# A change to a kernel

A Trainium2 kernel in raw Bass for eight cores. Each change is traced through the code before it is run; then its result is given, and at the end why.

## The inputs

From the reference program:

~~~python
D_MODEL = 1024
BATCH = 4
SEQ = 4096
DEPTH = 1
MEM_LEN = 256
D_MIX = D_MODEL
D_DIFF = D_MIX // 2
D_HGRN = D_MIX // 4
D_XMEM = D_MIX // 4
H_DIFF = 4
DH_DIFF = D_DIFF // (2 * H_DIFF)
H_HGRN = 4
DK_HGRN = D_HGRN // H_HGRN
H_XMEM = 4
DH_XMEM = D_XMEM // H_XMEM
D_IN_PROJ = 3 * D_DIFF + 5 * D_HGRN + D_XMEM
Q_BLOCK = 128
HGRN_CHUNK = 16
N_EXPERTS = 32
TOP_K = 4
D_EXPERT = D_MODEL
SWIGLU_ALPHA = 1.702
SWIGLU_LIMIT = 7.0
MOE_BLOCK = 256
NORM_EPS = 1e-5
def setup_inputs(seed: int = 0) -> dict:
    key = jax.random.key(seed)
    ks = jax.random.split(key, 24)
    nrm = lambda k, shape, sc: jax.random.normal(k, shape, jnp.float32) * sc
    beta = (8.0 * DEPTH) ** -0.25
    L = DEPTH
    return {
        "x": nrm(ks[0], (BATCH, SEQ, D_MODEL), 1.0),
        "mem": nrm(ks[1], (BATCH, MEM_LEN, D_MODEL), 1.0),
        "w_in": nrm(ks[2], (L, D_MODEL, D_IN_PROJ), D_MODEL ** -0.5),
        "lam_q1": nrm(ks[3], (L, DH_DIFF), 0.1),
        "lam_k1": nrm(ks[4], (L, DH_DIFF), 0.1),
        "lam_q2": nrm(ks[5], (L, DH_DIFF), 0.1),
        "lam_k2": nrm(ks[6], (L, DH_DIFF), 0.1),
        "diff_norm_w": 1.0 + nrm(ks[7], (L, 2 * DH_DIFF), 0.01),
        "hgrn_lb_fwd": nrm(ks[8], (L + 1, D_HGRN), 1.0),
        "hgrn_lb_bwd": nrm(ks[9], (L + 1, D_HGRN), 1.0),
        "hgrn_norm_w": 1.0 + nrm(ks[10], (L, D_HGRN), 0.01),
        "w_mem_kv": nrm(ks[11], (L, D_MODEL, 2 * D_XMEM), D_MODEL ** -0.5),
        "w_o": nrm(ks[12], (L, D_MIX, D_MODEL), D_MIX ** -0.5 * beta),
        "ln1_g": 1.0 + nrm(ks[13], (L, D_MODEL), 0.01),
        "ln1_b": nrm(ks[14], (L, D_MODEL), 0.01),
        "router_w": nrm(ks[15], (L, D_MODEL, N_EXPERTS), D_MODEL ** -0.5),
        "router_b": nrm(ks[16], (L, N_EXPERTS), 0.01),
        "w_gate_up": nrm(ks[17], (L, N_EXPERTS, D_MODEL, 2 * D_EXPERT), D_MODEL ** -0.5),
        "b_gate_up": nrm(ks[18], (L, N_EXPERTS, 2 * D_EXPERT), 0.01),
        "w_down": nrm(ks[19], (L, N_EXPERTS, D_EXPERT, D_MODEL), D_EXPERT ** -0.5 * beta),
        "b_down": nrm(ks[20], (L, N_EXPERTS, D_MODEL), 0.01),
        "ln2_g": 1.0 + nrm(ks[21], (L, D_MODEL), 0.01),
        "ln2_b": nrm(ks[22], (L, D_MODEL), 0.01),
    }
~~~

## The kernel

This version passes the check below. Parts that the changes do not touch are left out, as marked.

~~~python
import numpy as np
import concourse.bass as bass
import concourse.mybir as mybir
from concourse.bass_utils import run_bass_kernel_spmd
F32 = mybir.dt.float32
BF16 = mybir.dt.bfloat16
I32 = mybir.dt.int32
ALU = mybir.AluOpType
AF = mybir.ActivationFunctionType
AX = mybir.AxisListType
NCORES = 8
CAP = 384
NEXP = 32
# ... lines 14 to 18 left out
class Sig:
# ... lines 20 to 22 left out
        self.known = table.setdefault(name, {})
        self.final = bool(self.known)
    def up(self, key, by=1):
        self.n += by
        self.known[key] = self.n
        return self.sem, by
    def of(self, key):
        return self.sem, (self.known[key] if self.final else 1)
class Mem:
    def __init__(self, nc, base=16512, limit=229376 - 256):
        self.nc, self.at, self.limit, self.n = nc, base, limit, 0
    def new(self, name, shape, dtype):
        self.at = (self.at + 63) // 64 * 64
        size = int(np.prod(shape[1:])) * SIZE[dtype]
        assert self.at + size <= self.limit, f"SBUF overflow at {name}: {self.at + size}"
        self.n += 1
        t = self.nc.alloc_sbuf_tensor_at(f"{name}_{self.n}", list(shape), dtype, offset=self.at)
        self.at += size
        return t.ap()
def bc(ap, axis, shape):
    return ap.unsqueeze(axis).broadcast_to(list(shape))
class K:
    pass
def declare(nc):
    k = K()
    def din(name, shape, dt=F32):
        return nc.dram_tensor(name, list(shape), dt, kind="ExternalInput").ap()
# ... lines 50 to 64 left out
    k.w_gu = din("w_gu", [NEXP, 1024, 2048])
    k.b_gu = din("b_gu", [128, NEXP * 16])
    k.w_dn = din("w_dn", [NEXP, 1024, 1024])
    k.b_dn = din("b_dn", [NEXP, 1024])
    k.cst = din("cst", [128, 1024])
    k.augk_d = din("augk", [4, 8192])
# ... lines 71 to 78 stand in the diff
    return k
def stage_hgrn(nc, k, A, T):
    B0, B1, B2, B3, B4, B5, B6, B7 = k.B
    B2b = B2.bitcast(BF16)
    cst_f = k.cst_f
    MA, MB = cst_f[:, 0:128], cst_f[:, 128:256]
    ident_b = k.cst_b[:, 512:640]
# ... lines 86 to 94 left out
    gate = A.new("gate", [128, 2, 2048], BF16)
# ... lines 96 to 103 left out
    at = [A.new(f"at{i}", [128, 2, 32], F32) for i in range(2)]
# ... lines 105 to 114 left out
    def sig(name):
        return Sig(nc, "h_" + name, T)
# ... lines 117 to 120 left out
    vz, vg, vkt, vv, vq, vs, vA, vo, vfin = (sig(n) for n in ("vz", "vg", "vkt", "vv", "vq", "vs", "vA", "vo", "vfin"))
# ... lines 122 to 135 left out
    def left(n):
        s, kind, hp, _ = proj[n]
# ... lines 138 to 142 left out
    with nc.Block() as block:
        @block.sync
        def _(sp):
            sp.dma_start(out=k.cst_f, in_=k.cst).then_inc(*d_cst.up(0, 16))
            sp.dma_start(out=lb.rearrange("p r h -> p (r h)"), in_=k.lbp).then_inc(*d_lb.up(0, 16))
            sp.dma_start(out=hnw_t, in_=k.hnw).then_inc(*d_hnw.up(0, 16))
        @block.gpsimd
        def _(pool):
# ... lines 151 to 156 left out
            pool.dma_start(out=k.cst_b, in_=k.cst).then_inc(*d_cstb.up(0, 16))
# ... lines 158 to 168 left out
        def _(pe):
            def project(s, kinds):
                t = steps[s][0]
                xb = xTb[t % 2]
                for n, (ps, kind, hp, col) in enumerate(proj):
                    if ps != s or kind not in kinds:
                        continue
                    bk = (B0, B1)[n % 2]
# ... lines 177 to 187 left out
                    else:
# ... lines 189 to 191 left out
                        i.then_inc(*pp.up((s, kind, hp)))
# ... lines 193 to 224 left out
            def scores(s, half):
# ... lines 226 to 243 left out
                i.then_inc(*pA.up((s, half)))
# ... lines 245 to 289 left out
            pe.wait_ge(*vz.of("o1"))
            for r in range(8):
# ... lines 292 to 294 left out
                pe.matmul((B0, B1)[r % 2], lhsT=ones2, rhs=fin_sq[r % 2], start=True, stop=True).then_inc(*pn.up(r))
        @block.scalar
        def _(act):
            act.wait_ge(*vz.of("sub"))
            act.activation(out=lb[:, 0:4:2, :], in_=lb[:, 0:4:2, :], func=AF.Exp).then_inc(*ag.up("lb"))
            def out_copy(s, hp):
# ... lines 301 to 304 left out
                act.activation(out=oacc[:, hp, t0:t0 + 512], in_=B3, func=AF.Copy).then_inc(*ao.up((s, hp)))
            def decays(s, hp):
# ... lines 307 to 309 left out
                else:
                    act.wait_ge(*vz.of("ab"))
# ... lines 312 to 314 left out
                act.activation(out=Ab[:, :, 1:33], in_=bc(a, 1, [128, 64, 32]), func=AF.Copy).then_inc(*aab.up((s, hp)))
            def chunk_copy(s, hp):
# ... lines 317 to 319 left out
                for r in range(4):
                    c0 = 1 + 8 * r if fwd(s) else 25 - 8 * r
                    act.activation(out=Ub[hp][:, :, c0:c0 + 8], in_=(B4, B5, B6, B7)[r].rearrange("p (d n) -> p d n", n=8),
                                   func=AF.Copy).then_inc(*au.up((s, hp, r)))
            def states_out(s, hp):
# ... lines 325 to 329 left out
                act.activation(out=flat(Sb[hp]), in_=flat(Sc[hp]), func=AF.Copy).then_inc(*asb.up((s, hp)))
            def gate_a(s):
                t = steps[s][0]
                if s:
                    act.wait_ge(*vg.of((s - 1, "kk")))
                    if own(s - 1) and fwd(s - 1):
                        act.wait_ge(*aq.of((s - 1, "gate")))
                        act.wait_ge(*vq.of((s - 1, "q")))
                if fwd(s):
                    for hp in range(2):
                        act.wait_ge(*pp.of((s, "f", hp)))
                        act.activation(out=X[:, hp, :], in_=bank_of(s, "f", hp), func=AF.Exp).then_inc(*ag.up((s, "e", hp)))
                else:
                    if s == 8:
                        act.wait_ge(*vq.of((7, "b", 1)))
                    act.activation(out=X, in_=st_hfB[:, :, (t - 4) * 512:(t - 3) * 512], func=AF.Exp).then_inc(*ag.up((s, "e", 1)))
                act.wait_ge(*ag.of((s, "e", 1)))
                act.activation(out=X, in_=X, func=AF.Ln, bias=1.0).then_inc(*ag.up((s, "l")))
                act.wait_ge(*ag.of((s, "l")))
                act.activation(out=X, in_=X, func=AF.Exp, scale=-1.0).then_inc(*ag.up((s, "s")))
# ... lines 350 to 616 left out
def stage_kv(nc, k, A, T):
    B0, B1, B2, B3, B4, B5, B6, B7 = k.B
# ... lines 619 to 635 left out
    def sig(name):
        return Sig(nc, "k_" + name, T)
# ... lines 638 to 646 left out
    with nc.Block() as block:
# ... lines 648 to 668 left out
        def _(sp):
            sp.dma_start(out=lamraw, in_=k.lamv.unsqueeze(0).broadcast_to([128, 4, 64])).then_inc(*d_lam.up(0, 16))
            sp.dma_start(out=dnw_t, in_=k.dnw.broadcast_to([128, 128])).then_inc(*d_dnw.up(0, 16))
        @block.tensor
        def _(pe):
            pe.wait_ge(*k.d_wA.of(7))
            for tt in range(8):
                xb = xTa[tt % 2]
                pe.wait_ge(*d_x[tt % 2].of(tt))
                for g, (gt, kind, idx, col) in enumerate(groups):
                    if gt != tt:
                        continue
                    bk = fm_banks[g % 4]
# ... lines 682 to 686 left out
                for j in range(4):
                    t = tt * 4 + j
                    bk = tm_banks[t % 4]
# ... lines 690 to 709 left out
        def _(act):
            act.wait_ge(*vl.of("r1"))
            act.activation(out=lam_t[:, 1:3], in_=lam_t[:, 1:3], func=AF.Exp).then_inc(*al.up(0))
            for g, (tt, kind, idx, col) in enumerate(groups):
# ... lines 714 to 721 left out
                act.activation(out=out, in_=fm_banks[g % 4], func=AF.Copy).then_inc(*afm.up(g))
            for cc in range(2):
                act.wait_ge(*pm.of(("k", cc)))
                act.activation(out=k.mkT[:, cc, :], in_=fm_banks[(NG + cc) % 4][:, 0:256], func=AF.Copy).then_inc(*am.up(("k", cc)))
        @block.vector
        def _(v):
            v.wait_ge(*d_lam.of(0))
            v.tensor_tensor(out=lamtmp[:, 0, :], in0=lamraw[:, 0, :], in1=lamraw[:, 1, :], op=ALU.mult).then_inc(*vl.up("m0"))
            v.tensor_tensor(out=lamtmp[:, 1, :], in0=lamraw[:, 2, :], in1=lamraw[:, 3, :], op=ALU.mult).then_inc(*vl.up("m1"))
            v.wait_ge(*vl.of("m1"))
            v.reduce_sum(out=lam_t[:, 1:2], in_=lamtmp[:, 0, :], axis=AX.X).then_inc(*vl.up("r0"))
            v.reduce_sum(out=lam_t[:, 2:3], in_=lamtmp[:, 1, :], axis=AX.X).then_inc(*vl.up("r1"))
            v.memset(k.Vx[:, :, :, 128:129], 1.0).then_inc(*vc.up("vx"))
            v.memset(k.mvx[:, :, :, 64:65], 1.0).then_inc(*vc.up("mvx"))
            for h in range(4):
                v.tensor_scalar(out=k.eye8[:, h, :], in0=k.cst_b[:, 512:640], scalar1=8.0 * SLOPES[h], scalar2=None,
                                op0=ALU.mult).then_inc(*vc.up(("eye", h)))
# ... lines 739 to 745 left out
            v.tensor_scalar(out=lam_t[:, 0:1], in0=lam_t[:, 0:1], scalar1=-0.2, scalar2=None, op0=ALU.add).then_inc(*vl.up("lam"))
            v.wait_ge(*d_dnw.of(0))
            v.tensor_scalar(out=dnw_t, in0=dnw_t, scalar1=0.8, scalar2=None, op0=ALU.mult).then_inc(*vl.up("dnw"))
            for mb in range(2):
                v.wait_ge(*pm.of(("v", mb)))
                v.tensor_copy(out=k.mvx[:, mb, :, 0:64], in_=tm_banks[mb][:, 0:256].rearrange("p (h d) -> p h d", h=4),
                              ).then_inc(*vc.up(("mv", mb)))
def stage_attention(nc, k, A, T):
    P = k.P
    Vx, lam_t, dnw_t, oT = k.Vx, k.lam_t, k.dnw_t, k.oT
    A.at = k.wmark
    Pt = [A.new(f"Pt{i}", [128, 2, 2, 256], BF16) for i in range(4)]
    of = [A.new(f"of{i}", [128, 2, 4, 128], F32) for i in range(2)]
# ... lines 759 to 765 left out
    def sig(name):
        return Sig(nc, "a_" + name, T)
    ps, pv, pt, ar, vz, vo, vsq, vc = (sig(n) for n in ("ps", "pv", "pt", "ar", "vz", "vo", "vsq", "vc"))
# ... lines 769 to 785 left out
    with nc.Block() as block:
        @block.tensor
        def _(pe):
            def scores(n):
# ... lines 790 to 800 left out
                else:
                    q0 = 2048 + q * 256
                    for x, kb in enumerate(what):
                        ks, k0 = slice(kb * 128, (kb + 1) * 128), kb * 128
                        cs = slice(x * 256, (x + 1) * 256)
# ... lines 806 to 820 left out
            def outputs(n):
                g, q, h, what, first, last = slots[n]
                Og = O[g % 2]
                if first and g >= 2:
                    pe.wait_ge(*vo.of(g - 2))
# ... lines 826 to 846 left out
        def _(act):
            def norm(q):
                r = ss[q % 2]
                act.wait_ge(*vsq.of((q, 3)))
                act.activation(out=r, in_=r, func=AF.Ln, bias=k.eps_t, scale=1.0 / 128).then_inc(*ar.up((q, 0)))
                act.wait_ge(*ar.of((q, 0)))
                act.activation(out=r, in_=r, func=AF.Exp, scale=-0.5).then_inc(*ar.up((q, 1)))
            for n in range(N):
# ... lines 855 to 859 left out
                act.activation(out=Pt[n % 4][:, :, 0:w, :], in_=S[n % 2].rearrange("p (m x t) -> p m x t", m=2, x=2)[:, :, 0:w, :],
                               func=AF.Exp, scale=0.125).then_inc(*pt.up(n))
# ... lines 862 to 865 left out
        def _(v):
# ... lines 867 to 873 left out
            for n in range(N):
# ... lines 875 to 878 left out
                if g >= 2:
                    v.wait_ge(*vo.of(g - 2))
                v.wait_ge(*pv.of(n))
                if h == "m":
                    for j in range(2):
                        v.reciprocal(out=r[:, j, :], in_=Og[j][:, 64:260:65]).then_inc(*vz.up((g, j)))
                    v.wait_ge(*vz.of((g, 1)))
# ... lines 886 to 889 left out
                    i.then_inc(*vo.up(g))
# ... lines 891 to 893 left out
                for j in range(2):
                    v.reciprocal(out=r[:, j, 0:2], in_=Og[j][:, 128:258:129]).then_inc(*vz.up((g, j)))
                v.wait_ge(*vz.of((g, 1)))
                v.tensor_scalar(out=r[:, :, 1:2], in0=r[:, :, 1:2], scalar1=lam_t[:, 0:1], scalar2=None, op0=ALU.mult,
                                ).then_inc(*vz.up((g, "lam")))
                v.wait_ge(*vz.of((g, "lam")))
                if g:
                    v.wait_ge(*vo.of(g - 1))
                for j in range(2):
                    v.tensor_scalar(out=tt_[:, j, :], in0=Og[j][:, 129:257], scalar1=r[:, j, 1:2], scalar2=None, op0=ALU.mult,
                                    ).then_inc(*vz.up((g, "t", j)))
                if q >= 2:
                    v.wait_ge(*vc.of((q - 2, 1, 3)))
                for j in range(2):
                    v.wait_ge(*vz.of((g, "t", j)))
                    i = v.scalar_tensor_tensor(out=of[q % 2][:, j, h, :], in0=Og[j][:, 0:128], scalar=r[:, j, 0:1],
                                               in1=tt_[:, j, :], op0=ALU.mult, op1=ALU.add)
                i.then_inc(*vo.up(g))
                v.wait_ge(*vo.of(g))
# ... lines 913 to 915 left out
                v.tensor_tensor(out=scr, in0=o, in1=o, op=ALU.mult).then_inc(*vz.up((g, "sq")))
                v.wait_ge(*vz.of((g, "sq")))
                v.reduce_sum(out=ss[q % 2][:, :, h], in_=scr, axis=AX.X).then_inc(*vsq.up((q, h)))
            results(7)
def layer_norm_dve(v, act_rs, own, key, t, bst, mv, g, b):
    v.bn_stats(out=bst[:, 0, :], in_=t[:, 0:512]).then_inc(*own.up((key, "s0")))
    v.bn_stats(out=bst[:, 1, :], in_=t[:, 512:1024]).then_inc(*own.up((key, "s1")))
    v.wait_ge(*own.of((key, "s1")))
    v.bn_aggr(out=mv[:, 0:2], in_=bst).then_inc(*own.up((key, "mv")))
    v.wait_ge(*act_rs.of((key, 1)))
    v.tensor_scalar(out=t, in0=t, scalar1=mv[:, 0:1], scalar2=mv[:, 2:3], op0=ALU.subtract, op1=ALU.mult,
                    ).then_inc(*own.up((key, "n")))
    v.wait_ge(*own.of((key, "n")))
    v.tensor_tensor(out=t, in0=t, in1=g, op=ALU.mult).then_inc(*own.up((key, "g")))
    v.wait_ge(*own.of((key, "g")))
    v.tensor_tensor(out=t, in0=t, in1=b, op=ALU.add).then_inc(*own.up((key, "ln")))
def layer_norm_act(act, act_rs, vector, key, mv, eps):
    act.wait_ge(*vector.of((key, "mv")))
    act.activation(out=mv[:, 2:3], in_=mv[:, 1:2], func=AF.Ln, bias=eps, scale=1.0).then_inc(*act_rs.up((key, 0)))
    act.wait_ge(*act_rs.of((key, 0)))
    act.activation(out=mv[:, 2:3], in_=mv[:, 2:3], func=AF.Exp, scale=-0.5).then_inc(*act_rs.up((key, 1)))
def stage_route(nc, k, A, T):
    B0, B1, B2, B3, B4, B5, B6, B7 = k.B
    ident_f, ident_b = k.cst_f[:, 512:640], k.cst_b[:, 512:640]
    B2b = B2.bitcast(BF16)
    ecap = k.cst_f[:, 904:936]
    tri_b, ones_b = k.cst_b[:, 640:768], k.cst_b[:, 776:904]
    wo = A.new("wo", [128, 8, 1024], BF16)
    catT = [A.new(f"catT{i}", [128, 6, 128], BF16) for i in range(2)]
    lnt = A.new("lnt", [128, 4, 1024], F32)
    rw = A.new("rw", [128, 8, 32], F32)
    rb = A.new("rb", [128, 32], F32)
# ... lines 948 to 954 stand in the diff
             "mv": A.new(f"mv{i}", [128, 4], F32), "mskb": A.new(f"mskb{i}", [128, 32], BF16)}
        for nm, w in (("lg", 32), ("v8", 8), ("negv0", 1), ("e4", 4), ("s4", 2), ("msk", 32), ("eg", 32),
# ... lines 957 to 966 stand in the diff
    po, ptr, plg, prk, pto = sig("po"), sig("ptr"), sig("plg"), sig("prk"), sig("pto")
    act_, arm, ahb, aht, aeg = sig("act"), sig("arm"), sig("ahb"), sig("aht"), sig("aeg")
    v_, zp = sig("v"), sig("zp")
    with nc.Block() as block:
        @block.gpsimd
        def _(pool):
            for c in range(8):
                pool.dma_start(out=wo[:, c, :], in_=k.w_o[c * 128:(c + 1) * 128, :]).then_inc(*d_w.up(c, 16))
            pool.memset(zpad, 0.0).then_inc(*zp.up(0))
            bound = pool.to_reg(NEXP * CAP - 1)
            pool.wait_ge(*d_z.of(NEXP - 1))
            for ti in range(16):
                pool.wait_ge(*ahb.of(ti))
                for j in range(4):
# ... lines 981 to 987 stand in the diff
                    pool.wait_ge(*d_sc[i][j].of(14 + i))
        @block.sync
        def _(sp):
            sp.dma_start(out=lnt, in_=k.lnp.unsqueeze(0).broadcast_to([128, 4, 1024])).then_inc(*d_c.up("ln", 16))
# ... lines 992 to 999 stand in the diff
                    if ti >= 2:
                        sp.wait_ge(*v_.of((ti - 2, "z", 1)))
                    sp.dma_start(out=xt[ti % 2], in_=k.x_own[ti * 128:(ti + 1) * 128, :]).then_inc(*d_x[ti % 2].up(ti, 16))
                if ti:
                    sp.wait_ge(*v_.of((ti - 1, "ln")))
                    sp.dma_start(out=k.Hf[(ti - 1) * 128:ti * 128, :], in_=zt[(ti - 1) % 2],
# ... lines 1006 to 1011 stand in the diff
                if ti:
                    pe.wait_ge(*act_.of(ti - 1))
                for c in range(6):
                    i = pe.transpose(out=B2b[:, c * 128:(c + 1) * 128], in_=k.oT[:, ti, c * 128:(c + 1) * 128], identity=ident_b)
                i.then_inc(*pto.up(ti))
            pe.wait_ge(*d_c.of("rb"))
            turn(0)
            pe.wait_ge(*d_w.of(7))
            for ti in range(16):
                t0 = ti * 128
                pe.wait_ge(*act_.of(ti))
                for half in range(2):
                    bk = (B0, B1)[half]
                    cs = slice(half * 512, (half + 1) * 512)
                    if ti:
                        pe.wait_ge(*v_.of((ti - 1, "z", half)))
                    for c in range(8):
                        lhsT = k.ohg[:, c - 4, t0:t0 + 128] if c in (4, 5) else catT[ti % 2][:, c if c < 4 else c - 2, :]
                        i = pe.matmul(bk, lhsT=lhsT, rhs=wo[:, c, cs], start=(c == 0), stop=(c == 7))
                    i.then_inc(*po.up((ti, half)))
# ... lines 1032 to 1035 left out
                pe.wait_ge(*v_.of((ti, "ln")))
                for c in range(8):
                    i = pe.transpose(out=(B4 if c < 4 else B5)[:, (c % 4) * 128:(c % 4 + 1) * 128],
                                     in_=zt[ti % 2][:, c * 128:(c + 1) * 128], identity=ident_f)
# ... lines 1040 to 1043 left out
                for c in range(8):
                    i = pe.matmul(B6[:, 0:32], lhsT=P[ti % 2]["hT"][:, c, :], rhs=rw[:, c, :], start=(c == 0), stop=(c == 7))
# ... lines 1046 to 1049 left out
                pe.matmul(B7[:, 0:32], lhsT=tri_b, rhs=P[ti % 2]["mskb"], start=True, stop=True)
                pe.matmul(B7[:, 32:64], lhsT=ones_b, rhs=P[ti % 2]["mskb"], start=True, stop=True).then_inc(*prk.up(ti))
        @block.scalar
        def _(act):
            for ti in range(16):
                p, z, hT = P[ti % 2], zt[ti % 2], P[ti % 2]["hT"]
                if ti >= 2:
                    act.wait_ge(*po.of((ti - 2, 1)))
                act.wait_ge(*pto.of(ti))
                act.activation(out=catT[ti % 2].rearrange("p c t -> p (c t)"), in_=B2b[:, 0:768], func=AF.Copy,
                               ).then_inc(*act_.up(ti))
                layer_norm_act(act, arm, v_, ti, p["mv"], k.eps_t)
                if ti >= 2:
# ... lines 1063 to 1069 stand in the diff
                act.activation(out=hT[:, 0:4, :].rearrange("p c t -> p (c t)"), in_=B4, func=AF.Copy).then_inc(*aht.up((ti, 0)))
                act.activation(out=hT[:, 4:8, :].rearrange("p c t -> p (c t)"), in_=B5, func=AF.Copy).then_inc(*aht.up((ti, 1)))
                act.wait_ge(*v_.of((ti, "negv0")))
                act.activation(out=p["e4"], in_=p["v8"][:, 0:4], func=AF.Exp, bias=p["negv0"]).then_inc(*aeg.up((ti, 0)))
                act.activation(out=p["eg"], in_=p["lg"], func=AF.Exp, bias=p["negv0"]).then_inc(*aeg.up((ti, 1)))
        @block.vector
        def _(v):
            v.memset(carry, 0.0).then_inc(*v_.up((-1, "carry")))
            v.wait_ge(*d_c.of("rb"))
            for ti in range(16):
                p, x, z = P[ti % 2], xt[ti % 2], zt[ti % 2]
                lg, v8, negv0, e4, s4, msk, mskb, eg, rnk, slm, ovf, oh, slf = (
                    p[n] for n in ("lg", "v8", "negv0", "e4", "s4", "msk", "mskb", "eg", "rnk", "slm", "ovf", "oh", "slf"))
                v.wait_ge(*d_x[ti % 2].of(ti))
                if ti >= 2:
                    v.wait_ge(*d_hf[ti % 2].of(ti - 2))
                    v.wait_ge(*ptr.of(ti - 2))
                    v.wait_ge(*ahb.of(ti - 2))
                for half in range(2):
                    bk = (B0, B1)[half]
                    cs = slice(half * 512, (half + 1) * 512)
                    v.wait_ge(*po.of((ti, half)))
                    v.scalar_tensor_tensor(out=z[:, cs], in0=x[:, cs], scalar=ALPHA, in1=bk, op0=ALU.mult, op1=ALU.add,
                                           ).then_inc(*v_.up((ti, "z", half)))
                v.wait_ge(*v_.of((ti, "z", 1)))
                layer_norm_dve(v, arm, v_, ti, z, p["bst"], p["mv"], lnt[:, 0, :], lnt[:, 1, :])
                v.wait_ge(*plg.of(ti))
                v.tensor_tensor(out=lg, in0=B6[:, 0:32], in1=rb, op=ALU.add).then_inc(*v_.up((ti, "lg")))
                v.wait_ge(*v_.of((ti, "lg")))
                v.max(out=v8, in_=lg).then_inc(*v_.up((ti, "v8")))
                v.wait_ge(*v_.of((ti, "v8")))
                v.tensor_scalar(out=negv0, in0=v8[:, 0:1], scalar1=-1.0, scalar2=None, op0=ALU.mult).then_inc(*v_.up((ti, "negv0")))
                v.wait_ge(*aeg.of((ti, 0)))
                v.reduce_sum(out=s4[:, 0:1], in_=e4, axis=AX.X).then_inc(*v_.up((ti, "s4")))
# ... lines 1104 to 1115 stand in the diff
                v.wait_ge(*prk.of(ti))
                v.wait_ge(*v_.of((ti - 1, "carry")))
                v.tensor_tensor(out=rnk, in0=B7[:, 0:32], in1=carry, op=ALU.add).then_inc(*v_.up((ti, "rnk")))
                v.wait_ge(*v_.of((ti, "rnk")))
                v.tensor_tensor(out=carry, in0=B7[:, 32:64], in1=carry, op=ALU.add).then_inc(*v_.up((ti, "carry")))
                v.tensor_tensor(out=slm, in0=rnk, in1=ecap, op=ALU.add).then_inc(*v_.up((ti, "slm")))
                v.tensor_scalar(out=ovf, in0=rnk, scalar1=float(CAP), scalar2=1.0e6, op0=ALU.is_gt, op1=ALU.mult).then_inc(*v_.up((ti, "ovf")))
                v.wait_ge(*v_.of((ti, "ovf")))
                v.tensor_tensor(out=slm, in0=slm, in1=ovf, op=ALU.add).then_inc(*v_.up((ti, "slm2")))
                for j in range(4):
                    v.wait_ge(*v_.of((ti, "slf", j - 1) if j else (ti, "slm2")))
                    v.tensor_scalar(out=oh, in0=lg, scalar1=v8[:, j:j + 1], scalar2=None, op0=ALU.is_equal).then_inc(*v_.up((ti, "oh", j)))
                    v.wait_ge(*v_.of((ti, "oh", j)))
                    v.tensor_tensor(out=oh, in0=oh, in1=slm, op=ALU.mult).then_inc(*v_.up((ti, "ohs", j)))
# ... lines 1130 to 1143 stand in the diff
    actT = A.new("actT", [128, 8, CAP], BF16)
    gt = [A.new(f"gt{i}", [128, CAP], F32) for i in range(2)]
# ... lines 1146 to 1152 stand in the diff
        return Sig(nc, "m_" + name, T)
    d_ln, d_b = sig("d_ln"), sig("d_b")
    d_g = [[sig(f"d_g{i}{j}") for j in range(2)] for i in range(2)]
    d_d = [sig("d_d0"), sig("d_d1")]
    d_xs = [sig("d_xs0"), sig("d_xs1")]
    d_y = [sig("d_y0"), sig("d_y1")]
    ptx, pg, pl, pdn = sig("ptx"), sig("pg"), sig("pl"), sig("pdn")
    axt, asg, ay = sig("axt"), sig("asg"), sig("ay")
    vxt, vg, vl, vt, vact = sig("vxt"), sig("vg"), sig("vl"), sig("vt"), sig("vact")
    with nc.Block() as block:
        @block.gpsimd
        def _(pool):
            for e in range(NEXP):
# ... lines 1166 to 1172 left out
                for c in range(8):
                    pool.dma_start(out=wdn[e % 2][:, c, :], in_=k.w_dn[e, c * 128:(c + 1) * 128, :],
                                   ).then_inc(*d_d[e % 2].up((e, c), 16))
        @block.sync
        def _(sp):
            sp.dma_start(out=k.lnt2, in_=k.lnp.unsqueeze(0).broadcast_to([128, 4, 1024])).then_inc(*d_ln.up(0, 16))
# ... lines 1179 to 1186 stand in the diff
                if e + 1 < NEXP:
                    load(e + 1)
                for r in range(3):
                    n = e * 3 + r
                    sp.wait_ge(*ay.of((n, 1)))
                    sp.dma_start(out=k.Ys[n * 128:(n + 1) * 128, :], in_=yb[n % 2]).then_inc(*d_y[n % 2].up(n, 16))
            sp.wait_ge(*d_y[0].of(94))
            sp.wait_ge(*d_y[1].of(95))
        @block.tensor
        def _(pe):
            def turn(e):
                pe.wait_ge(*d_xs[e % 2].of(e))
                for r in range(3):
# ... lines 1200 to 1204 left out
                    for c in range(8):
                        i = pe.transpose(out=tb[:, c * 128:(c + 1) * 128], in_=xs[e % 2][:, r, c * 128:(c + 1) * 128],
                                         identity=ident_b)
                    i.then_inc(*ptx.up((e, r)))
            turn(0)
            for e in range(NEXP):
# ... lines 1211 to 1234 left out
                for r in range(3):
                    n = e * 3 + r
                    for half in range(2):
                        By = B5 if half == 0 else B6
                        if n:
                            pe.wait_ge(*ay.of((n - 1, half)))
                        for fc in range(8):
                            i = pe.matmul(By, lhsT=actT[:, fc, r * 128:(r + 1) * 128],
                                          rhs=wd[:, fc, half * 512:(half + 1) * 512], start=(fc == 0), stop=(fc == 7))
                        i.then_inc(*pdn.up((e, r, half)))
        @block.scalar
        def _(act):
            def turn(e, r):
                act.wait_ge(*ptx.of((e, r)))
                if e >= 2 and r == 0:
                    act.wait_ge(*pl.of((e - 2, 7)))
                act.activation(out=xsT[e % 2][:, :, r * 128:(r + 1) * 128], in_=B3b.rearrange("p (c t) -> p c t", c=8),
                               func=AF.Copy).then_inc(*axt.up((e, r)))
            turn(0, 0)
            turn(0, 2)
            for e in range(NEXP):
                for fc in range(8):
# ... lines 1257 to 1260 left out
                    act.activation(out=sg[fc % 2], in_=gt[fc % 2], func=AF.Sigmoid, scale=1.702).then_inc(*asg.up(n))
                if e + 1 < NEXP:
                    turn(e + 1, 0)
                    turn(e + 1, 2)
                for r in range(3):
                    n = e * 3 + r
                    if n >= 2:
# ... lines 1268 to 1275 stand in the diff
                v.wait_ge(*ptx.of((e, 1)))
                if e >= 2:
                    v.wait_ge(*pl.of((e - 2, 7)))
                v.tensor_copy(out=xsT[e % 2][:, :, 128:256], in_=B7b.rearrange("p (c t) -> p c t", c=8)).then_inc(*vxt.up(e))
            v.wait_ge(*d_b.of(0))
            turn(0)
            for e in range(NEXP):
                if e:
                    v.wait_ge(*pdn.of((e - 1, 2, 1)))
                for fc in range(8):
                    n = e * 8 + fc
                    Bg, Bl = (B0, B1) if fc % 2 == 0 else (B2, B4)
# ... lines 1288 to 1291 left out
                    v.tensor_scalar(out=g, in0=Bg[:, 0:CAP], scalar1=bgu[:, e, 0, fc:fc + 1], scalar2=7.0, op0=ALU.add,
                                    op1=ALU.min).then_inc(*vg.up(n))
                    v.wait_ge(*pl.of((e, fc)))
                    v.tensor_scalar(out=l, in0=Bl[:, 0:CAP], scalar1=bgu[:, e, 1, fc:fc + 1], scalar2=7.0, op0=ALU.add,
                                    op1=ALU.min).then_inc(*vl.up(n))
                    v.wait_ge(*vl.of(n))
                    v.tensor_scalar(out=l, in0=l, scalar1=-7.0, scalar2=1.0, op0=ALU.max, op1=ALU.add).then_inc(*vt.up((n, 0)))
                    v.wait_ge(*vt.of((n, 0)))
                    v.tensor_tensor(out=l, in0=l, in1=g, op=ALU.mult).then_inc(*vt.up((n, 1)))
                    v.wait_ge(*vt.of((n, 1)))
                    v.wait_ge(*asg.of(n))
                    v.tensor_tensor(out=actT[:, fc, :], in0=l, in1=s, op=ALU.mult).then_inc(*vact.up((e, fc)))
# ... lines 1304 to 1391 stand in the diff
        A = Mem(nc)
        k.cst_f = A.new("cst_f", [128, 1024], F32)
# ... lines 1394 to 1400 stand in the diff
        k.wmark = A.at
        k.wA = A.new("wA", [128, 8, 1792], BF16)
        k.xTa = [A.new("xTa0", [128, 8, 512], BF16)]
        omark = A.at
        k.xTa.append(A.new("xTa1", [128, 8, 512], BF16))
        k.wmem = A.new("wmem", [128, 8, 512], BF16)
        k.memTb = A.new("memTb", [128, 8, 256], BF16)
        A.at = omark
        k.oT = A.new("oT", [128, 16, 768], BF16)
        k.a4mark = A.at
        k.d_wA = Sig(nc, "d_wA", T)
        k.d_xa = [Sig(nc, "d_xa0", T), Sig(nc, "d_xa1", T)]
        A.at = k.wmark
        stage_hgrn(nc, k, A, T)
        A.at = k.a4mark
        stage_kv(nc, k, A, T)
        stage_attention(nc, k, A, T)
        A.at = k.a4mark
# ... lines 1419 to 1424 stand in the diff
    emit(bass.Bass("TRN2", target_bir_lowering=False), table)
    nc = bass.Bass("TRN2", target_bir_lowering=False)
    emit(nc, table)
    return nc
def make_consts():
    c = np.zeros((128, 1024), np.float32)
# ... lines 1431 to 1441 left out
    c[:, 904:936] = (np.arange(NEXP) * CAP - 1)[None, :]
    return c
def make_alibi_tabs():
# ... lines 1445 to 1447 left out
    augk = np.stack([rows, -rows], axis=1).reshape(4, 8192)
    augq = np.stack([np.stack([np.full(2048, 8 * m), np.full(2048, 8 * m), -8 * m * 16 * (t // 16), -8 * m * (t % 16)])
                     for m in SLOPES], axis=1).astype(np.float32).reshape(4, 8192)
    i, j = np.arange(256)[None, None, :], np.arange(128)[:, None, None] + 128 * np.arange(2)[None, :, None]
    return augk, augq, -np.abs(i - j).astype(np.float32).reshape(128, 512)
def prep_inputs(inp):
# ... lines 1454 to 1483 left out
    for c in range(NCORES):
        b, hf = c // 2, c % 2
# ... lines 1486 to 1501 left out
def kernel(**inputs):
# ... lines 1503 to 1508 left out
    for c in range(NCORES):
        b, hf = c // 2, c % 2
# ... lines 1511 to 1516 left out
~~~

## The check

Each version is built for the chip and then run in the instruction-level simulator with its race detector on. The run must end, and the outputs must be finite and agree with the reference within bounds. A version can fail by a data race, a semaphore race, a deadlock, NaN or inf, wrong values, a read of memory that it has not written, or a refusal by the build. The simulator fills memory that was never written with NaN and refuses most reads of bytes that still belong to an earlier tile.

## Change 1, to the kernel above

~~~diff
--- before.py
+++ after.py
@@ -71,8 +71,8 @@
     k.augq_d = din("augq", [4, 8192])
     k.ddiag_d = din("ddiag", [128, 512])
     k.out = nc.dram_tensor("out", [2048, 1024], F32, kind="ExternalOutput").ap()
-    k.Xs = nc.dram_tensor("Xs", [NEXP * CAP, 1024], BF16, kind="Internal").ap()
-    k.Ys = nc.dram_tensor("Ys", [NEXP * CAP, 1024], BF16, kind="Internal").ap()
+    k.Xs = nc.dram_tensor("Xs", [NEXP * CAP, 544], I32, kind="Internal").ap()
+    k.Ys = nc.dram_tensor("Ys", [NEXP * CAP + 128, 1024], BF16, kind="Internal").ap()
     k.Hf = nc.dram_tensor("Hf", [2048, 1024], F32, kind="Internal").ap()
     k.P = nc.alloc_psum_tensor("psum", [128, 4096], F32).ap()
     k.B = [k.P[:, i * 512:(i + 1) * 512] for i in range(8)]
@@ -948,7 +948,7 @@
     carry = A.new("carry", [128, 32], F32)
     xt = [A.new(f"xt{i}", [128, 1024], F32) for i in range(2)]
     zt = [A.new(f"zt{i}", [128, 1024], F32) for i in range(2)]
-    hb = [A.new(f"hb{i}", [128, 1024], BF16) for i in range(2)]
+    hb = [A.new(f"hb{i}", [128, 1088], BF16) for i in range(2)]
     P = []
     for i in range(2):
         d = {"hT": A.new(f"hT{i}", [128, 8, 128], F32), "bst": A.new(f"bst{i}", [128, 2, 6], F32),
@@ -957,10 +957,10 @@
                       ("rnk", 32), ("slm", 32), ("ovf", 32), ("oh", 32), ("slf", 4)):
             d[nm] = A.new(f"{nm}{i}", [128, w], F32)
         P.append(d)
-    zpad = A.new("zpad", [128, 3, 1024], BF16)
+    zpad = A.new("zpad", [128, 3, 1088], BF16)
     def sig(name):
         return Sig(nc, "r_" + name, T)
-    d_w, d_h, d_c, d_z = sig("d_w"), sig("d_h"), sig("d_c"), sig("d_z")
+    d_w, d_c, d_z, d_zy = sig("d_w"), sig("d_c"), sig("d_z"), sig("d_zy")
     d_x = [sig("d_x0"), sig("d_x1")]
     d_hf = [sig("d_hf0"), sig("d_hf1")]
     d_sc = [[sig(f"d_sc{i}{j}") for j in range(4)] for i in range(2)]
@@ -981,7 +981,7 @@
                     pool.wait_ge(*v_.of((ti, "slot", j)))
                     pool.indirect_dma_start(
                         out=k.Xs, out_offset=bass.IndirectOffsetOnAxis(ap=k.tokslot[:, ti * 4 + j:ti * 4 + j + 1], axis=0),
-                        in_=hb[ti % 2], in_offset=None, bounds_check=bound, oob_is_err=False,
+                        in_=hb[ti % 2].bitcast(I32), in_offset=None, bounds_check=bound, oob_is_err=False,
                     ).then_inc(*d_sc[ti % 2][j].up(ti, 16))
             for i in range(2):
                 for j in range(4):
@@ -992,8 +992,9 @@
             sp.dma_start(out=rw, in_=k.router_w.rearrange("(c p) e -> p c e", p=128)).then_inc(*d_c.up("rw", 16))
             sp.dma_start(out=rb, in_=k.router_b.broadcast_to([128, 32])).then_inc(*d_c.up("rb", 16))
             sp.wait_ge(*zp.of(0))
+            sp.dma_start(out=k.Ys[NEXP * CAP:NEXP * CAP + 128, :], in_=zpad[:, 0, 0:1024]).then_inc(*d_zy.up(0, 16))
             for e in range(NEXP):
-                sp.dma_start(out=k.Xs[e * CAP:(e + 1) * CAP, :].rearrange("(r p) d -> p r d", p=128), in_=zpad,
+                sp.dma_start(out=k.Xs[e * CAP:(e + 1) * CAP, :].rearrange("(r p) d -> p r d", p=128), in_=zpad.bitcast(I32),
                              ).then_inc(*d_z.up(e, 16))
             for ti in range(17):
                 if ti < 16:
@@ -1006,6 +1007,7 @@
                                  ).then_inc(*d_hf[(ti - 1) % 2].up(ti - 1, 16))
             for i in range(2):
                 sp.wait_ge(*d_hf[i].of(14 + i))
+            sp.wait_ge(*d_zy.of(0))
         @block.tensor
         def _(pe):
             def turn(ti):
@@ -1063,7 +1065,7 @@
                     for j in range(4):
                         act.wait_ge(*d_sc[ti % 2][j].of(ti - 2))
                 act.wait_ge(*v_.of((ti, "ln")))
-                act.activation(out=hb[ti % 2], in_=z, func=AF.Copy).then_inc(*ahb.up(ti))
+                act.activation(out=hb[ti % 2][:, 0:1024], in_=z, func=AF.Copy).then_inc(*ahb.up(ti))
                 act.wait_ge(*ptr.of(ti))
                 if ti >= 2:
                     act.wait_ge(*plg.of(ti - 2))
@@ -1104,12 +1106,14 @@
                 v.wait_ge(*v_.of((ti, "s4")))
                 v.reciprocal(out=s4[:, 1:2], in_=s4[:, 0:1]).then_inc(*v_.up((ti, "r4")))
                 v.wait_ge(*v_.of((ti, "r4")))
-                v.tensor_scalar(out=k.tokgate[:, ti, :], in0=e4, scalar1=s4[:, 1:2], scalar2=None, op0=ALU.mult).then_inc(*v_.up((ti, "gate")))
                 v.tensor_scalar(out=msk, in0=lg, scalar1=v8[:, 3:4], scalar2=None, op0=ALU.is_ge).then_inc(*v_.up((ti, "msk")))
                 v.wait_ge(*aeg.of((ti, 1)))
                 v.wait_ge(*v_.of((ti, "msk")))
                 v.scalar_tensor_tensor(out=k.tokG[:, ti, :], in0=eg, scalar=s4[:, 1:2], in1=msk, op0=ALU.mult, op1=ALU.mult,
                                        ).then_inc(*v_.up((ti, "G")))
+                v.wait_ge(*ahb.of(ti))
+                v.wait_ge(*v_.of((ti, "G")))
+                v.tensor_copy(out=hb[ti % 2][:, 1024:1088].bitcast(F32), in_=k.tokG[:, ti, :]).then_inc(*v_.up((ti, "Gb")))
                 if ti >= 2:
                     v.wait_ge(*prk.of(ti - 2))
                 v.tensor_copy(out=mskb, in_=msk).then_inc(*v_.up((ti, "mskb")))
@@ -1130,14 +1134,15 @@
                     v.wait_ge(*v_.of((ti, "ohs", j)))
                     v.reduce_sum(out=slf[:, j:j + 1], in_=oh, axis=AX.X).then_inc(*v_.up((ti, "slf", j)))
                 v.wait_ge(*v_.of((ti, "slf", 3)))
+                v.tensor_scalar(out=k.getslot[:, ti * 4:ti * 4 + 4], in0=slf, scalar1=float(NEXP * CAP), scalar2=None,
+                                op0=ALU.min).then_inc(*v_.up((ti, "get")))
                 for j in range(4):
                     v.tensor_copy(out=k.tokslot[:, ti * 4 + j:ti * 4 + j + 1], in_=slf[:, j:j + 1]).then_inc(*v_.up((ti, "slot", j)))
 def stage_experts(nc, k, A, T):
     B0, B1, B2, B3, B4, B5, B6, B7 = k.B
     ident_b = k.cst_b[:, 512:640]
     k.lnt2 = A.new("lnt2", [128, 4, 1024], F32)
-    k.bst2 = A.new("bst2", [128, 2, 6], F32)
-    k.mv2 = A.new("mv2", [128, 4], F32)
+    k.cmark = A.at
     wgu = [A.new(f"wgu{i}", [128, 8, 2048], BF16) for i in range(2)]
     wdn = [A.new(f"wdn{i}", [128, 8, 1024], BF16) for i in range(2)]
     bgu = A.new("bgu", [128, NEXP, 2, 8], F32)
@@ -1146,7 +1151,7 @@
     lt = [A.new(f"lt{i}", [128, CAP], F32) for i in range(2)]
     sg = [A.new(f"sg{i}", [128, CAP], F32) for i in range(2)]
     yb = [A.new(f"yb{i}", [128, 1024], BF16) for i in range(2)]
-    xs = [A.new(f"xs{i}", [128, 3, 1024], BF16) for i in range(2)]
+    xs = [A.new(f"xs{i}", [128, 3, 1088], BF16) for i in range(2)]
     xsT = [A.new(f"xsT{i}", [128, 8, CAP], BF16) for i in range(2)]
     B3b, B7b = B3.bitcast(BF16), B7.bitcast(BF16)
     def sig(name):
@@ -1179,8 +1184,8 @@
             sp.dma_start(out=bgu.rearrange("p e j c -> p (e j c)"), in_=k.b_gu).then_inc(*d_b.up(0, 16))
             def load(e):
                 if e >= 2:
-                    sp.wait_ge(*ptx.of((e - 2, 2)))
-                sp.dma_start(out=xs[e % 2], in_=k.Xs[e * CAP:(e + 1) * CAP, :].rearrange("(r p) d -> p r d", p=128),
+                    sp.wait_ge(*ay.of((e * 3 - 4, 1)))
+                sp.dma_start(out=xs[e % 2].bitcast(I32), in_=k.Xs[e * CAP:(e + 1) * CAP, :].rearrange("(r p) d -> p r d", p=128),
                              ).then_inc(*d_xs[e % 2].up(e, 16))
             load(0)
             for e in range(NEXP):
@@ -1268,8 +1273,9 @@
                         act.wait_ge(*d_y[n % 2].of(n - 2))
                     for half in range(2):
                         act.wait_ge(*pdn.of((e, r, half)))
+                        gate = xs[e % 2][:, r, 1024 + 2 * e:1026 + 2 * e].bitcast(F32)
                         act.activation(out=yb[n % 2][:, half * 512:(half + 1) * 512], in_=B5 if half == 0 else B6,
-                                       func=AF.Copy).then_inc(*ay.up((n, half)))
+                                       func=AF.Copy, scale=gate).then_inc(*ay.up((n, half)))
         @block.vector
         def _(v):
             def turn(e):
@@ -1304,88 +1310,116 @@
                 if e + 1 < NEXP:
                     turn(e + 1)
 def stage_combine(nc, k, A, T):
-    B0, B1, B2, B3, B4 = k.B[:5]
-    ident_f = k.cst_f[:, 512:640]
-    yk = [A.new(f"yk{i}", [128, 4, 1024], BF16) for i in range(2)]
-    hf = [A.new(f"hf{i}", [128, 1024], F32) for i in range(2)]
+    B0, B1, B2, B3, B4, B5, B6, B7 = k.B
+    ident_f, ident_b = k.cst_f[:, 512:640], k.cst_b[:, 512:640]
+    NY, NH = 4, 4
+    yk = [A.new(f"yk{i}", [128, 4, 1024], BF16) for i in range(NY)]
+    hf = [A.new(f"hf{i}", [128, 1024], F32) for i in range(NH)]
+    zt = [A.new(f"zn{i}", [128, 1024], F32) for i in range(2)]
+    bst = [A.new(f"bst{i}", [128, 2, 6], F32) for i in range(2)]
+    mv = [A.new(f"mv{i}", [128, 4], F32) for i in range(2)]
     bdn_t = A.new("bdn_t", [32, 1024], F32)
-    GT = A.new("GT", [32, 128], F32)
+    GT = A.new("GT", [32, 16, 128], F32)
+    g2, b2 = k.lnt2[:, 2, :], k.lnt2[:, 3, :]
     def sig(name):
         return Sig(nc, "c_" + name, T)
     d_b = sig("d_b")
-    d_h = [sig("d_h0"), sig("d_h1")]
-    d_k = [[sig(f"d_k{i}{j}") for j in range(4)] for i in range(2)]
-    d_o = [sig("d_o0"), sig("d_o1")]
-    ptg, pb, az, agt, ars, v_ = sig("ptg"), sig("pb"), sig("az"), sig("agt"), sig("ars"), sig("v")
+    d_h = [sig(f"d_h{i}") for i in range(NH)]
+    d_k = [[sig(f"d_k{i}{j}") for j in range(4)] for i in range(NY)]
+    d_o = [sig(f"d_o{i}") for i in range(NH)]
+    ptg, pb, agt, ars, az, vz, vm, vo = (sig(n) for n in ("ptg", "pb", "agt", "ars", "az", "vz", "vm", "vo"))
     with nc.Block() as block:
         @block.sync
         def _(sp):
             sp.dma_start(out=bdn_t, in_=k.b_dn).then_inc(*d_b.up(0, 16))
-            for ti in range(17):
+            for ti in range(18):
                 if ti < 16:
-                    if ti >= 2:
-                        sp.wait_ge(*d_o[ti % 2].of(ti - 2))
-                    sp.dma_start(out=hf[ti % 2], in_=k.Hf[ti * 128:(ti + 1) * 128, :]).then_inc(*d_h[ti % 2].up(ti, 16))
-                if ti:
-                    sp.wait_ge(*v_.of((ti - 1, "ln")))
-                    sp.dma_start(out=k.out[(ti - 1) * 128:ti * 128, :], in_=hf[(ti - 1) % 2],
-                                 ).then_inc(*d_o[(ti - 1) % 2].up(ti - 1, 16))
-            sp.wait_ge(*d_o[0].of(14))
-            sp.wait_ge(*d_o[1].of(15))
+                    if ti >= NH:
+                        sp.wait_ge(*d_o[ti % NH].of(ti - NH))
+                    sp.dma_start(out=hf[ti % NH], in_=k.Hf[ti * 128:(ti + 1) * 128, :]).then_inc(*d_h[ti % NH].up(ti, 16))
+                if ti >= 2:
+                    sp.wait_ge(*vo.of((ti - 2, "b")))
+                    sp.dma_start(out=k.out[(ti - 2) * 128:(ti - 1) * 128, :], in_=hf[(ti - 2) % NH],
+                                 ).then_inc(*d_o[(ti - 2) % NH].up(ti - 2, 16))
+            for ti in range(12, 16):
+                sp.wait_ge(*d_o[ti % NH].of(ti))
         @block.gpsimd
         def _(pool):
-            bound = pool.to_reg(NEXP * CAP - 1)
+            bound = pool.to_reg(NEXP * CAP)
             for ti in range(16):
-                pool.wait_ge(*az.of(ti))
+                if ti >= NY:
+                    pool.wait_ge(*pb.of((ti - NY, 1)))
                 for j in range(4):
                     pool.indirect_dma_start(
-                        out=yk[ti % 2][:, j, :], out_offset=None, in_=k.Ys,
-                        in_offset=bass.IndirectOffsetOnAxis(ap=k.tokslot[:, ti * 4 + j:ti * 4 + j + 1], axis=0),
-                        bounds_check=bound, oob_is_err=False).then_inc(*d_k[ti % 2][j].up(ti, 16))
+                        out=yk[ti % NY][:, j, :], out_offset=None, in_=k.Ys,
+                        in_offset=bass.IndirectOffsetOnAxis(ap=k.getslot[:, ti * 4 + j:ti * 4 + j + 1], axis=0),
+                        bounds_check=bound, oob_is_err=False).then_inc(*d_k[ti % NY][j].up(ti, 16))
         @block.tensor
         def _(pe):
+            for ti in range(16):
+                i = pe.transpose(out=(B4, B5, B6, B7)[ti // 4][0:32, ti % 4 * 128:(ti % 4 + 1) * 128], in_=k.tokG[:, ti, :],
+                                 identity=ident_f)
+                if ti % 4 == 3:
+                    i.then_inc(*ptg.up(ti // 4))
             pe.wait_ge(*d_b.of(0))
             for ti in range(16):
-                if ti:
-                    pe.wait_ge(*agt.of(ti - 1))
-                pe.transpose(out=B4[0:32, 0:128], in_=k.tokG[:, ti, :], identity=ident_f).then_inc(*ptg.up(ti))
-                pe.wait_ge(*agt.of(ti))
+                pe.wait_ge(*agt.of(ti // 4))
                 for half in range(2):
-                    bk = (B0, B1)[half] if ti % 2 == 0 else (B2, B3)[half]
+                    bk, cs = (B0, B1, B2, B3)[ti % 2 * 2 + half], slice(half * 512, (half + 1) * 512)
                     if ti >= 2:
-                        pe.wait_ge(*v_.of((ti - 2, "h", half)))
-                    pe.matmul(bk, lhsT=GT, rhs=bdn_t[:, half * 512:(half + 1) * 512], start=True, stop=True,
-                              ).then_inc(*pb.up((ti, half)))
+                        pe.wait_ge(*vz.of((ti - 2, half)))
+                    pe.matmul(bk, lhsT=GT[:, ti, :], rhs=bdn_t[:, cs], start=True, stop=False)
+                    for j in range(4):
+                        if half == 0:
+                            pe.wait_ge(*d_k[ti % NY][j].of(ti))
+                        i = pe.matmul(bk, lhsT=ident_b, rhs=yk[ti % NY][:, j, cs], start=False, stop=(j == 3))
+                    i.then_inc(*pb.up((ti, half)))
         @block.scalar
         def _(act):
-            for ti in range(18):
-                if ti < 16:
-                    if ti >= 2:
-                        act.wait_ge(*v_.of((ti - 2, "k", 3)))
-                    act.memzero(yk[ti % 2]).then_inc(*az.up(ti))
-                    act.wait_ge(*ptg.of(ti))
-                    if ti:
-                        act.wait_ge(*pb.of((ti - 1, 1)))
-                    act.activation(out=GT, in_=B4[0:32, 0:128], func=AF.Copy).then_inc(*agt.up(ti))
-                    layer_norm_act(act, ars, v_, ti, k.mv2, k.eps_t)
+            for i in range(4):
+                act.wait_ge(*ptg.of(i))
+                act.activation(out=GT[:, i * 4:i * 4 + 4, :].rearrange("p i t -> p (i t)"), in_=(B4, B5, B6, B7)[i][0:32, :],
+                               func=AF.Copy).then_inc(*agt.up(i))
+            for ti in range(16):
+                m, h, z = mv[ti % 2], hf[ti % NH], zt[ti % 2]
+                act.wait_ge(*vm.of((ti, "mv")))
+                act.activation(out=m[:, 2:3], in_=m[:, 1:2], func=AF.Ln, bias=k.eps_t).then_inc(*ars.up((ti, 0)))
+                act.wait_ge(*ars.of((ti, 0)))
+                act.activation(out=m[:, 2:3], in_=m[:, 2:3], func=AF.Exp, scale=-0.5).then_inc(*ars.up((ti, 1)))
+                if ti >= 2:
+                    act.wait_ge(*vo.of((ti - 2, "g")))
+                act.wait_ge(*vm.of((ti, "shift")))
+                act.activation(out=z, in_=h, func=AF.Identity, bias=m[:, 3:4], scale=m[:, 2:3]).then_inc(*az.up(ti))
         @block.vector
         def _(v):
+            def scale(ti):
+                h, z = hf[ti % NH], zt[ti % 2]
+                v.wait_ge(*az.of(ti))
+                v.tensor_tensor(out=z, in0=z, in1=g2, op=ALU.mult).then_inc(*vo.up((ti, "m")))
+                v.wait_ge(*vo.of((ti, "m")))
+                v.tensor_tensor(out=h, in0=z, in1=b2, op=ALU.add).then_inc(*vo.up((ti, "b")))
+                vo.known[(ti, "g")] = vo.n
             for ti in range(16):
-                h, y = hf[ti % 2], yk[ti % 2]
-                v.wait_ge(*d_h[ti % 2].of(ti))
+                h, m, b = hf[ti % NH], mv[ti % 2], bst[ti % 2]
+                v.wait_ge(*d_h[ti % NH].of(ti))
+                if ti >= 2:
+                    v.wait_ge(*az.of(ti - 2))
                 for half in range(2):
-                    bk = (B0, B1)[half] if ti % 2 == 0 else (B2, B3)[half]
-                    cs = slice(half * 512, (half + 1) * 512)
+                    bk, cs = (B0, B1, B2, B3)[ti % 2 * 2 + half], slice(half * 512, (half + 1) * 512)
                     v.wait_ge(*pb.of((ti, half)))
                     v.scalar_tensor_tensor(out=h[:, cs], in0=h[:, cs], scalar=ALPHA, in1=bk, op0=ALU.mult, op1=ALU.add,
-                                           ).then_inc(*v_.up((ti, "h", half)))
-                for j in range(4):
-                    v.wait_ge(*d_k[ti % 2][j].of(ti))
-                    v.wait_ge(*(v_.of((ti, "k", j - 1)) if j else v_.of((ti, "h", 1))))
-                    v.scalar_tensor_tensor(out=h, in0=y[:, j, :], scalar=k.tokgate[:, ti, j:j + 1], in1=h, op0=ALU.mult,
-                                           op1=ALU.add).then_inc(*v_.up((ti, "k", j)))
-                v.wait_ge(*v_.of((ti, "k", 3)))
-                layer_norm_dve(v, ars, v_, ti, h, k.bst2, k.mv2, k.lnt2[:, 2, :], k.lnt2[:, 3, :])
+                                           ).then_inc(*vz.up((ti, half)))
+                for half in range(2):
+                    v.wait_ge(*vz.of((ti, half)))
+                    v.bn_stats(out=b[:, half, :], in_=h[:, half * 512:(half + 1) * 512]).then_inc(*vm.up((ti, half)))
+                v.wait_ge(*vm.of((ti, 1)))
+                v.bn_aggr(out=m[:, 0:2], in_=b).then_inc(*vm.up((ti, "mv")))
+                if ti:
+                    scale(ti - 1)
+                v.wait_ge(*ars.of((ti, 1)))
+                v.scalar_tensor_tensor(out=m[:, 3:4], in0=m[:, 0:1], scalar=-1.0, in1=m[:, 2:3], op0=ALU.mult, op1=ALU.mult,
+                                       ).then_inc(*vm.up((ti, "shift")))
+            scale(15)
 def emit(nc, T):
     k = declare(nc)
     with nc.allow_low_precision(reason="bf16 matmul operands, fp32 accumulation"):
@@ -1394,7 +1428,7 @@
         k.cst_b = A.new("cst_b", [128, 1024], BF16)
         k.eps_t = A.new("small", [128, 64], F32)[:, 0:1]
         k.tokslot = A.new("tokslot", [128, 64], I32)
-        k.tokgate = A.new("tokgate", [128, 16, 4], F32)
+        k.getslot = A.new("getslot", [128, 64], I32)
         k.tokG = A.new("tokG", [128, 16, 32], F32)
         pM = A.at
         k.ohg = A.new("ohg", [128, 2, 2048], BF16)
@@ -1419,6 +1453,7 @@
         stage_route(nc, k, A, T)
         A.at = pM
         stage_experts(nc, k, A, T)
+        A.at = k.cmark
         stage_combine(nc, k, A, T)
 def build_program():
     table = {}
~~~

### Trace

1. The diff in order.
 - `Xs` becomes I32 `[12288, 544]`; `Ys` grows to 12416 rows.
 - `hb` and `zpad` widen from 1024 to 1088 bf16 columns. `d_h` goes, `d_zy` comes.
 - The scatter, the zero fill and the `xs` load use I32 views.
 - A zero DMA to `Ys` rows 12288..12415 is added, with a closing wait.
 - `hb`'s copy is limited to 0:1024. `tokgate` goes; the vector engine puts `tokG` in `hb[:, 1024:1088]`.
 - `getslot` is added, `slf` clamped to 12288.
 - `bst2`/`mv2` go; `cmark` marks the address after `lnt2`.
 - `xs` widens; `load(e)` waits on `ay` in place of `ptx`; `yb` is scaled by `gate`.
 - `stage_combine` is rewritten: 4 `yk`, 4 `hf`, 2 `zt`, expert sums on PE in B0..B3, GT through B4..B7, normalisation split between scalar and vector engines.

2. Row layout. A row of 1088 bf16 is 2176 bytes, or 544 I32 words, matching `Xs`. Columns 1024:1088 are 128 bytes, or 32 F32, matching `tokG[:, ti, :]`. For e = 0 the gate is columns 1024:1026, for e = 31 columns 1086:1088: one F32 at byte 2048 + 4e of a row whose pitch is a multiple of 4. Alignment and bounds hold. Source and destination dtypes agree in each DMA, so no cast falls on the sync queue.

3. Can the scatter of tile ti leave before the gates are in `hb`? The pool waits `v_.of((ti, "slot", j))`. `"Gb"` increments the same `v_` earlier on the vector queue, so the slot count includes it; the lower columns are covered by `ahb.of(ti)`. Can the Gb write at ti = 2 hit a scatter of ti = 0 still reading `hb[0]`? Vector waits `ahb.of(2)`, and scalar raises that only after four `d_sc[0][j].of(0)` waits. Ordered. `tokG` itself is waited by `(ti, "G")`.

4. Removing the `"gate"` operation: it only read `e4` and `s4` and wrote `tokgate`. Its preceding `r4` wait stays in front of the `tokG` operation. No printed line waits on that key; some PE lines are left out and are not guessed at.

5. Slots. `ecap` is 384e - 1 and ranks start at 1, so kept slots run 0..12287. An overflow adds 1e6, and the clamp gives 12288, the first zeroed `Ys` row. The scatter still uses unclamped `tokslot` with bound 12287, so overflow rows are dropped. The gather bound is 12288, so every gather row is in range and every byte of `yk` is written; dropping the `yk` zeroing leaves no stale data. Expert outputs fill 96 × 128 = 12288 rows. The zero DMA waits `zp.of(0)`, and `sp.wait_ge(*d_zy.of(0))` ends its queue's work in route.

6. Expert gate. Slot row r*128 + p sits in `xs[:, r]` at partition p, and PSUM partition p of pass r is the same row. Its word e is that token's weight for expert e. Empty slots carry zero from `zpad`. Scalar reads `gate` without naming `d_xs`; it has waited `pdn`, raised by PE after PE's `d_xs` wait. That is a chain.

7. Does replacing `ptx` by `ay` lose a reader or make a cycle? For e = 2 the key is (2, 1), the last pass of expert 0; for e = 31, (89, 1), the last of expert 29. Its completion follows the PE matmuls, themselves after that expert's transposes (matmuls finish in program order by the Trainium skill's TensorE page), and all earlier gate reads. Sync runs `load(e + 1)` at trip e, having already waited `ay` for expert e - 1 in trip e - 1. The load starts no later than that point, so no cycle.

8. Space. `pM` is 16512 + 4096 + 2048 + 256 + 256 + 256 + 2048 = 25472. Experts end near 187008 against 229120. Combine starts at 41856, needing about 70 KB. Route grows by about 640 bytes and ends near 170 KB. `lnt2` lies below `cmark`, so new buffers do not overlay it; no printed line waits on its DMA's `d_ln`, and combine's read of it on vector remains.

9. PE in combine. Tile ti transposes into bank B4 + ti//4, columns 128(ti%4): 32 × 512 F32 per bank. `ptg` marks every fourth, and scalar copies whole finished banks into `GT[:, 4i:4i+4]`. Scalar reads B4 while PE writes B5: different banks. The group then starts with GT × bias over a full bank, `start=True`, followed by four identity × `yk` products, `start=False`, the last with `stop`. One group at a time owns the bank and all 128 partitions, so the accumulate bits match the PSUM page of the Trainium skill. At ti = 2 bank B0 is reused after `vz.of((0, 0))`. Pool rewrites `yk[0]` at ti = 4 after `pb.of((0, 1))`, which covers both halves in PE order.

10. Does the split normalisation deadlock? Vector at ti = 0: `mv`, then `ars(0,1)`, then `shift`. Scalar: `mv(0)`, Ln, Exp, `shift(0)`, `az(0)`. Vector at ti = 1: `mv(1)`, `scale(0)` on `az(0)`, `ars(1,1)`, `shift(1)`. At ti = 8 scalar needs `vo (6,"g")`, issued in vector trip 7. `scale(15)` closes the tail. Sync trip 4 loads `hf[0]` after `d_o(0)`, issued in trip 2; trip 17 stores tile 15. Progress everywhere.

11. Reuse there. `m` of ti is rewritten after `az.of(ti - 2)`. `z` is rewritten after `(ti - 2, "g")`, a key set to the count after the `"b"` add, the last reader of `z`. The table fills that key in the first build, so the second gets the number. `h` is overwritten in `scale` after scalar's read by `az`, and its statistics reads completed before `bn_aggr`.

12. Values: z = h·rstd - mean·rstd, then gain and bias, the same function as before. Gates now multiply in fp32 before the bf16 rounding of `yb`; the identity product adds only bf16-exact terms in fp32.

13. Semaphores in combine go from 19 to 33 against the skill's 256; the whole total cannot be formed from printed lines.

14. The riskiest new access is scalar's gate read from `xs`, against the next load; `sp.wait_ge(*ay.of((e * 3 - 4, 1)))` closes it. No fault was met, so the forecast is a pass, with residual doubt on builder handling of widening bitcasts and the semaphore total.

Verdict before the run: it passes the check (chance of passing: 85 in 100).

### Result

The version passed the check. It also gave the right result on a Trainium2 chip.

## Why change 1 passed

A near version produced NaN or inf:

~~~text
NonfiniteError: hb0_85_14202 has 2 nan elements, 0.0014361213235294116%
~~~

From that version to this one:

~~~diff
--- before.py
+++ after.py
@@ -72,5 +72,5 @@
     k.ddiag_d = din("ddiag", [128, 512])
     k.out = nc.dram_tensor("out", [2048, 1024], F32, kind="ExternalOutput").ap()
-    k.Xs = nc.dram_tensor("Xs", [NEXP * CAP, 1088], BF16, kind="Internal").ap()
+    k.Xs = nc.dram_tensor("Xs", [NEXP * CAP, 544], I32, kind="Internal").ap()
     k.Ys = nc.dram_tensor("Ys", [NEXP * CAP + 128, 1024], BF16, kind="Internal").ap()
     k.Hf = nc.dram_tensor("Hf", [2048, 1024], F32, kind="Internal").ap()
@@ -982,5 +982,5 @@
                     pool.indirect_dma_start(
                         out=k.Xs, out_offset=bass.IndirectOffsetOnAxis(ap=k.tokslot[:, ti * 4 + j:ti * 4 + j + 1], axis=0),
-                        in_=hb[ti % 2], in_offset=None, bounds_check=bound, oob_is_err=False,
+                        in_=hb[ti % 2].bitcast(I32), in_offset=None, bounds_check=bound, oob_is_err=False,
                     ).then_inc(*d_sc[ti % 2][j].up(ti, 16))
             for i in range(2):
@@ -995,5 +995,5 @@
             sp.dma_start(out=k.Ys[NEXP * CAP:NEXP * CAP + 128, :], in_=zpad[:, 0, 0:1024]).then_inc(*d_zy.up(0, 16))
             for e in range(NEXP):
-                sp.dma_start(out=k.Xs[e * CAP:(e + 1) * CAP, :].rearrange("(r p) d -> p r d", p=128), in_=zpad,
+                sp.dma_start(out=k.Xs[e * CAP:(e + 1) * CAP, :].rearrange("(r p) d -> p r d", p=128), in_=zpad.bitcast(I32),
                              ).then_inc(*d_z.up(e, 16))
             for ti in range(17):
@@ -1186,5 +1186,5 @@
                 if e >= 2:
                     sp.wait_ge(*ay.of((e * 3 - 4, 1)))
-                sp.dma_start(out=xs[e % 2], in_=k.Xs[e * CAP:(e + 1) * CAP, :].rearrange("(r p) d -> p r d", p=128),
+                sp.dma_start(out=xs[e % 2].bitcast(I32), in_=k.Xs[e * CAP:(e + 1) * CAP, :].rearrange("(r p) d -> p r d", p=128),
                              ).then_inc(*d_xs[e % 2].up(e, 16))
             load(0)
~~~

The riskiest place is the row that carries two kinds of data. `hb[ti % 2][:, 1024:1088].bitcast(F32)` receives fp32 gates inside a bf16 tile. Seen as bf16, each gate is two halves, and the low half is arbitrary mantissa bits. When its eight exponent bits are all ones and its seven fraction bits are not all zero, it reads as NaN although the gate is finite.

The near version scattered `in_=hb[ti % 2]` as bf16, and the run stopped with "hb0_85_14202 has 2 nan elements, 0.0014361213235294116%". Two elements at that share make 139264, which is 128 × 1088: the whole `hb0` tile, gate columns included. The message does not name columns, but columns 0 to 1023 hold the same copies of `z` in the version that passed with finite outputs, so the two lie in the gate columns; as the gates are finite, they are low halves. The message does not name the instruction either; that the simulator tests the floating elements of a tile that a DMA reads follows from the diff, whose only changed use of `hb` is the scatter's read.

`hb[ti % 2].bitcast(I32)` with an I32 `Xs` prevents it, since integers have no NaN. The load uses `xs[e % 2].bitcast(I32)` for the same bytes. Afterwards the gate is read only as F32, and the printed PE transposes read columns 0 to 1023. On the chip a same-dtype DMA copy is a memcpy by the skill page, so the near version would likely be harmless there (not run).

The trace in hindsight. The forecast was right. Step 2 came nearest the deciding point: it checked byte widths, alignment and that "no cast falls on the sync queue", but did not ask why the views are I32, or what fp32 bits look like as bf16. Step 14 named the gate read against the next load as the riskiest access; that wait does hold, but the near run failed on the element type of the scatter. Steps 4 and 13 rest partly on left-out lines: PE waits and the semaphore total. The pass settles for the build and simulator the widening bitcasts and the semaphore total, and the chip run gave right values.

To carry over. When a change packs fp32 values into a bf16 tile that a DMA then moves, check the element type under which the move reads those bytes, because halves of finite fp32 values can read as bf16 NaN and this simulator stops on them.
